# A change to a kernel

A Trainium2 kernel in raw Bass. Each change is traced through the code before it is run; then its result is given, and at the end why.

## The inputs

From the reference program:

~~~python
D_MODEL = 1024
BATCH = 1
SEQ = 2048
DEPTH = 1
DEC_BATCH = 8
DEC_SEQ = 1
PAST_LEN = 16384
PAGE_SIZE = 128
ML_HEADS = 4
ML_DK = D_MODEL // 8
ML_DV = D_MODEL // 8
ML_WIDTH = ML_HEADS * ML_DV
ML_QK_WIDTH = ML_HEADS * ML_DK
ML_CHUNK = 128
CM_HEADS = 4
CM_HEAD_DIM = D_MODEL // 8
CM_WIDTH = CM_HEADS * CM_HEAD_DIM
CM_CHUNK = 128
MIX_WIDTH = ML_WIDTH + CM_WIDTH
IN_SIZES = (ML_QK_WIDTH, ML_QK_WIDTH, ML_WIDTH, ML_WIDTH, ML_HEADS, ML_HEADS, CM_WIDTH, CM_WIDTH)
N_IN = sum(IN_SIZES)
D_FF = -(-8 * D_MODEL // (3 * 256)) * 256
N_MOD = 6
EPS = 1e-6
kernel_name = "hybrid_mlstm_chunkmlp_decode_step"
_drawn_inputs = setup_inputs
def setup_inputs(seed: int = 0) -> dict:
    key = jax.random.key(seed)
    ks = jax.random.split(key, 24)
    f = jnp.float32
    nrm = lambda k_, s: jax.random.normal(k_, s, f)
    inp = {}
    inp['x_prompt'] = nrm(ks[0], (BATCH, SEQ, D_MODEL))
    inp['x_sample'] = nrm(ks[1], (DEC_BATCH, DEC_SEQ, D_MODEL))
    inp['c_prompt'] = nrm(ks[2], (BATCH, D_MODEL))
    inp['c_sample'] = nrm(ks[3], (DEC_BATCH, D_MODEL))
    inp['state_mlstm_C'] = 0.5 * nrm(ks[4], (DEPTH, DEC_BATCH, ML_HEADS, ML_DV, ML_DK))
    inp['state_mlstm_n'] = 0.5 * nrm(ks[5], (DEPTH, DEC_BATCH, ML_HEADS, ML_DK))
    inp['state_mlstm_m'] = nrm(ks[6], (DEPTH, DEC_BATCH, ML_HEADS))
    inp['w_ada'] = nrm(ks[7], (DEPTH, D_MODEL, N_MOD * D_MODEL)) * D_MODEL ** -0.5
    inp['b_ada'] = 0.02 * nrm(ks[8], (DEPTH, N_MOD * D_MODEL))
    inp['g_norm1'] = 1.0 + 0.05 * nrm(ks[9], (DEPTH, D_MODEL))
    inp['w_in'] = nrm(ks[10], (DEPTH, D_MODEL, N_IN)) * D_MODEL ** -0.5
    f_bias = jnp.broadcast_to(jnp.linspace(3.0, 6.0, ML_HEADS, dtype=f), (DEPTH, ML_HEADS))
    i_bias = 0.1 * nrm(ks[11], (DEPTH, ML_HEADS))
    inp['b_gate'] = jnp.concatenate([i_bias, f_bias + 0.05 * nrm(ks[12], (DEPTH, ML_HEADS))], axis=-1)
    inp['g_mlstm_head'] = 1.0 + 0.05 * nrm(ks[13], (DEPTH, ML_HEADS, ML_DV))
    inp['ln_v_g'] = 1.0 + 0.05 * nrm(ks[14], (DEPTH, CM_HEADS, CM_HEAD_DIM))
    inp['ln_v_b'] = 0.02 * nrm(ks[15], (DEPTH, CM_HEADS, CM_HEAD_DIM))
    inp['w_s'] = nrm(ks[16], (DEPTH, CM_HEADS, CM_CHUNK, CM_CHUNK)) * CM_CHUNK ** -0.5
    inp['b_s'] = 1.0 + 0.1 * nrm(ks[17], (DEPTH, CM_HEADS, CM_CHUNK))
    inp['w_out'] = nrm(ks[18], (DEPTH, MIX_WIDTH, D_MODEL)) * MIX_WIDTH ** -0.5
    inp['g_norm2'] = 1.0 + 0.05 * nrm(ks[19], (DEPTH, D_MODEL))
    inp['w_gate_up'] = nrm(ks[20], (DEPTH, D_MODEL, 2 * D_FF)) * D_MODEL ** -0.5
    inp['w_down'] = nrm(ks[21], (DEPTH, D_FF, D_MODEL)) * D_FF ** -0.5
    inp['g_final'] = 1.0 + 0.05 * nrm(ks[22], (D_MODEL,))
    return inp
def setup_inputs(seed=0):
    import zlib
    import numpy as np
    out = dict(_drawn_inputs(seed))
    spreads = {}
    factors = {'g_mlstm_head': 4.37, 'ln_v_b': 2.856}
    for name, (base, spread) in spreads.items():
        noise = np.random.default_rng([zlib.crc32(name.encode()), seed]).standard_normal(out[name].shape)
        drawn = base * np.exp(spread * noise) if base else spread * noise
        out[name] = __import__('jax').numpy.asarray(drawn.astype(out[name].dtype))
    for name, factor in factors.items():
        out[name] = (out[name] * factor).astype(out[name].dtype)
    return out
~~~

## The kernel

This version passes the check below. Parts that the changes do not touch are left out, as marked.

~~~python
from contextlib import ExitStack
import concourse.bass as bass
from concourse import mybir
F32 = mybir.dt.float32
F32R = mybir.dt.float32r
BF16 = mybir.dt.bfloat16
ALU = mybir.AluOpType
ACT = mybir.ActivationFunctionType
AX = mybir.AxisListType
P = 128
D = 1024
KT = D // P
SEQ = 2048
BLK = 512
NBLK = SEQ // BLK
TT = BLK // P
H = 4
# ... lines 18 to 20 left out
NB = 8
# ... lines 22 to 29 left out
EPS = 1e-6
QSCALE = float(P) ** -0.5
MASKED = -1.0e30
IN_COLS = [c0 + P * i for c0 in (V0, K0, Q0, S0, O0, U0) for i in range(H)]
N_WIN = len(IN_COLS)
N_OUT = KT
S_OUT = N_WIN
S_UP = S_OUT + N_OUT
S_DOWN = S_UP + 2 * FT
OUT_Q = KT // 2
DOWN_Q = FT // 2
N_DOWN = 2 * DOWN_Q
NSLAB = S_DOWN + N_DOWN
NORM_AT = (5, 7)
MAX_ROWS_AT = 9
PRE = [0, 1, 2, 3, "R1", 4, "V0", "R2", 5, "V1", "R3", 6, "V2", 7, "R4", "V3", 8, 9, "COL", 10, "WD", 11]
# ... lines 46 to 52 stand in the diff
SCANS_AT = 6
TH_IN = N_ADA
N_TH_IN = 7
TURN_AT = range(2, 2 + N_ADA - N_ADA0)
PR_G1, PR_G2, PR_HEAD, PR_LNG, PR_GF = 0, 8, 16, 20, 24
NPR = 32
class Signal:
    def __init__(self, sem, per=0, before=0):
        self.sem, self.per, self.before = sem, per, before
    def at(self, blk, n):
        return blk * self.per + (self.before + n)
def hybrid_step(nc, x_prompt, x_sample, c_prompt, c_sample, state_C, state_n, state_m, w_ada, b_ada,
# ... lines 65 to 68 left out
    with ctx:
        base = 16896
        def place(name, shape, dt, at):
            return nc.alloc_sbuf_tensor_at(name, shape, dt, offset=base + at)
# ... lines 73 to 90 left out
        work, WK = new("work", [P, 4, BLK], F32)
# ... lines 92 to 94 left out
        kb = 1024
        qT = place("qT", [P, H, BLK], F32, U)
        kT = place("kT", [P, H, BLK], F32, U + 8 * kb)
        vT = place("vT", [P, H, BLK], F32, U + 16 * kb)
        v_tm = place("v_tm", [P, TT, H, PN], F32, U + 24 * kb)
        V = U + 32 * kb + 512
        sigT = place("sigT", [P, H, BLK], F32, V)
        uT = place("uT", [P, H, BLK], F32, V + 8 * kb)
        vsT = place("vsT", [P, H, BLK], F32, V + 16 * kb)
        mix_hi = place("mix_hi", [P, 2 * H, BLK], F32R, V + 24 * kb)
        mix_lo = place("mix_lo", [P, 2 * H, BLK], F32R, V + 40 * kb)
        rows = place("rows", [P, 8, BLK], F32, V)
        s_mixp = place("s_mixp", [P, 2 * H, GRP], F32, U + 8 * kb)
        decay = place("decay", [P, TT, H, P], F32, V)
        vs_tm = place("vs_tm", [P, TT, H, P], F32, V + 24 * kb)
        hm = place("hm", [P, TT, H, P], F32, U + 16 * kb)
        E_sb = place("E_sb", [P, H, P], F32, X1)
        P_sb = place("P_sb", [P, H, P], F32, X1 + 2 * kb)
        vg = place("vg", [P, H, PN], F32, X1 + 4 * kb)
        k_tm = place("k_tm", [P, H, P], F32, X1 + 6 * kb + 128)
        col = place("col", [P, TT, P], F32, X1 + 8 * kb + 128)
        RT = place("RT", [P, BLK], F32, X1 + 10 * kb + 128)
        R1 = place("R1", [P, BLK], F32, X1 + 12 * kb + 128)
        CN, _ = new("CN", [P, H, PN], F32)
# ... lines 119 to 133 left out
        A2, _ = new("A2", [P, KT], F32)
        gb, _ = new("gb", [P, 1], F32)
        onecol, _ = new("onecol", [P, 1], F32)
        onerow, _ = new("onerow", [P, P], F32)
        zrow = last_row[0:H, :]
        half, _ = new("half", [P, 32], F32)
        dg, DG = new("dg", [P, TT, P], F32)
        junk = place("junk", [P, D], BF16, DG)
        up_junk = place("up_junk", [P, D], BF16, WK)
# ... lines 143 to 146 left out
        WD, _ = new("WD", [P, TT, H], F32)
        dd, _ = new("dd", [P, 4, H], F32)
        SS, _ = new("SS", [P, TT, H], F32)
# ... lines 150 to 152 left out
        MV, _ = new("MV", [P, TT, H, 2], F32)
# ... lines 154 to 178 left out
        ada_stage = [place(f"ada_stage{i}", [P, KT * BLK], F32, U + at * kb + 512) for i, at in enumerate((72, 56))]
        in_stage = [place(f"in_stage{i}", [P, KT * BLK], F32, U + at * kb) for i, at in enumerate((28, 72))]
        mod0 = place("mod0", [R, N_ADA0 * BLK], F32, X1 + 4 * kb)
        mod_ring = place("mod_ring", [R, 4, BLK], F32, U + 48 * kb + 512)
        proj_row = place("proj_row", [NB, BLK], F32, DG)
        proj = place("proj", [NB, 6 * HW], F32, U + 56 * kb + 512)
        mixTs = place("mixTs", [P, 2 * H, NB], F32, WK + 7 * kb + 768)
        prm = place("prm", [NPR, P], F32, HT + 27 * kb)
        C0 = place("C0", [P, NB, H, P], F32, U + 72 * kb + 512)
        hrow = place("hrow", [NB, D], F32, X1)
        g1b = place("g1b", [NB, D], F32, U)
        tmp0 = place("tmp0", [NB, D], F32, U + 4 * kb)
        qk_at = [[U + (48 + 2 * i) * kb + 512 for i in range(4)],
                 [U + 68 * kb + 512, U + 70 * kb + 512, WK, WK + 2 * kb], [X1 + 2 * i * kb for i in range(4)]]
        q_all = [place(f"q_all{b}", [P, HW], F32, qk_at[b // 2 % 3][b % 2]) for b in range(NB)]
        k_all = [place(f"k_all{b}", [P, HW], F32, qk_at[b // 2 % 3][2 + b % 2]) for b in range(NB)]
        lnrow = place("lnrow", [NB, 2, HW], F32, U + 60 * kb + 512)
        xs = place("xs", [R, D], F32, WK)
        dots = place("dots", [NB, HW], F32, DG)
        w_raw = place("w_raw", [P, H, P], F32, X1 + 12 * kb)
        gw_raw = place("gw_raw", [P, 2, KT, H], F32, HL + 14 * kb)
        lnb_lh = place("lnb_lh", [2, H, P], F32, X1)
        cmb_rh = place("cmb_rh", [2, H, P], F32, X1 + 2 * kb)
        n0 = place("n0", [NB, H, P], F32, U + 6 * kb)
        bcx = place("bcx", [NB, 4, H, NB], F32, WK + 7 * kb + 256)
        colq = place("colq", [P, 16, H, NB], F32, WK + 4 * kb)
        sm = {}
        sm_at = [WK + 6 * kb]
        for n, w in (("g", 8), ("pg", 8), ("bg", 8), ("nA", 4), ("e", 4), ("l", 4), ("lf", 4), ("mi", 4), ("m", 4),
                     ("m0", 4), ("em", 4), ("qk", 4), ("nq", 4), ("den", 4), ("den2", 4), ("quant", 16),
                     ("sums", 1), ("mean2", 1), ("r", 1), ("w00", 4), ("bs0", 4), ("mean", 4), ("var", 4),
                     ("rv", 4)):
            sm[n] = place("sm_" + n, [NB, w], F32, sm_at[0])
            sm_at[0] += 32 if w <= 8 else 64
        assert sm_at[0] <= WK + 7 * kb + 256
        assert base + top[0] <= 229344, top[0]
        gt1 = place("gt1", [P, D], F32, U)
# ... lines 216 to 222 left out
        SP_, EP_, N1, N2 = bank[4:8]
# ... lines 224 to 226 left out
        s_gu = N1[:, 0:FT * 2 * NB].rearrange("p (i u b) -> p i u b", u=2, b=NB)
        VST_BANK = [T[0], T[1], N1, N2]
        ML_BANK = [T[0], T[1], SP_, EP_]
        CMS_BANK = [SP_, EP_, N1, N2]
        NT_BANK = [SP_, EP_, N1, N2]
        FIRST_NORM_BANK = [EP_, G[0], SP_, N1, N2, T[0], G[1], T[1]]
        UP_NORM_BANK = [G[0], SP_, EP_, N1, N2, T[0], T[1], G[1]]
# ... lines 234 to 236 left out
        def sem(name):
            if name not in sems:
                sems[name] = ctx.enter_context(nc.semaphore(name))
            return sems[name]
        def signal(name, per, before=0):
# ... lines 242 to 246 left out
        evac = signal("evac", N_WIN + FT, 1)
# ... lines 248 to 293 left out
        num_done = signal("num_done", TT)
# ... lines 295 to 332 left out
        def thin_bank(t):
            return (G if t < N_ADA0 else (N1, N2) if t < N_ADA else T)[t % 2]
# ... lines 335 to 341 left out
        def _(sp):
# ... lines 343 to 363 left out
            def sample_loads(s):
# ... lines 365 to 379 left out
                for g in QK_LOADS.get(s, ()):
                    if g == 2:
                        sp.wait_ge(x1_free.sem, x1_free.at(NBLK - 1, 1))
                    if g == 3:
                        sp.wait_ge(sem("C_upd"), 2)
# ... lines 385 to 388 left out
            def window_loads(blk, last=False):
                for s in range(2, N_WIN):
# ... lines 391 to 455 left out
            with sp.Fori(0, NBLK - 1) as blk:
                sp_block(blk)
            sp_last(NBLK - 1)
            y_last = y_prompt[0].rearrange("(b i p) d -> b p i d", p=P, i=TT)[NBLK - 1]
            for i in range(TT):
                sp.wait_ge(sem("y_row"), i + 1)
                sp.wait_ge(y_left.sem, y_left.at(NBLK - 1, i + 1))
# ... lines 463 to 465 left out
        def _(pool):
# ... lines 467 to 478 left out
            def power(done, out, src, width, rows):
                pool.tensor_tensor(out, src, half[0:rows, 0:width], ALU.pow).then_inc(done, 1)
# ... lines 481 to 483 left out
            def root(blk, n):
                pool.wait_ge(ms.sem, ms.at(blk, MEANS[n]))
                power(rs.sem, rrt[:, :], msq[:, :], TT, P)
            def tile_root(blk, i):
                pool.wait_ge(ms.sem, ms.at(blk, i + 1))
                t = i % TT
                power(rs.sem, rrt[:, t:t + 1], msq[:, t:t + 1], 1, P)
# ... lines 491 to 497 left out
            power(sem("r1s"), sm["r"][:, :], sm["mean2"][:, :], 1, NB)
# ... lines 499 to 507 left out
            def heads_norm(blk, c):
                pool.wait_ge(ssm_done.sem, ssm_done.at(blk, c + 1))
                power(rml_done.sem, rml[:, c, :], SSm[:, c, :], H, P)
# ... lines 511 to 521 left out
            def samples_mixing():
                done = sem("hcm")
                pool.wait_ge(sem("vars"), 1)
                power(sem("rvs"), sm["rv"][:, :], sm["var"][:, :], H, NB)
# ... lines 526 to 531 left out
                pool.tensor_tensor(vs8, vs8, lnrow[:, 1, :], ALU.add).then_inc(done, 1)
                pool.wait_ge(done, 3)
                pool.tensor_tensor(by_head(q8), by_head(vs8), each_head(sm["w00"][:, :]), ALU.mult).then_inc(done, 1)
                pool.wait_ge(done, 4)
                pool.tensor_tensor(by_head(lnrow[:, 0, :]), by_head(q8), each_head(sm["bs0"][:, :]), ALU.add).then_inc(done, 1)
                pool.wait_ge(done, 5)
                pool.tensor_tensor(q8, lnrow[:, 0, :], u8, ALU.mult).then_inc(done, 1)
            def pool_block(blk, last):
                if last:
# ... lines 541 to 550 stand in the diff
                    else:
                        pool.wait_ge(b_done.sem, b_done.at(blk, c))
                    pool.wait_ge(vtm_done.sem, vtm_done.at(blk, c + 1))
                    wg = each_head(col[:, c, 96:96 + H], PN)
# ... lines 555 to 560 stand in the diff
                pool.wait_ge(lnv_done.sem, lnv_done.at(blk, 1))
                power(rln_done.sem, by_row(rln), by_row(lnv), TT * H, P)
                pool.wait_ge(rln_done.sem, rln_done.at(blk, 1))
                pool.wait_ge(lnv_done.sem, lnv_done.at(blk, 2))
                v = vs_tm[:, :, :, :].rearrange("p c h e -> p (c h) e")
                pool.tensor_tensor(v, v, each_head(by_row(rln)), ALU.mult).then_inc(vn_done.sem, 1)
                heads_norm(blk, TT - 1)
                for i in range(TT):
                    tile_root(blk, i)
# ... lines 570 to 603 left out
            def sample_root(n):
                pool.wait_ge(sem("s_mean"), n)
                power(sem("s_root"), s_r[:, :], s_ms[:, :], NB, P)
            with pool.Fori(0, NBLK - 1) as blk:
                pool_block(blk, False)
            pool_block(NBLK - 1, True)
            pool.wait_ge(sem("fin_out"), 48)
        @block.scalar
        def _(act):
# ... lines 613 to 654 left out
            def load_states(i):
                b = slice(i * (NB // 2), (i + 1) * (NB // 2))
                fetch("C_in", C0[:, b, :, :], state_C[0, b].rearrange("b h e d -> e b h d"))
            def for_samples(step):
                if step == "SG":
                    act.wait_ge(sem("proj_in"), 48)
                    act.activation(proj[:, GATE0:], proj[:, GATE0:], ACT.Gelu_apprx_tanh)\
                        .then_inc(sem("gelus"), 1)
                    act.wait_ge(sem("nAs"), 1)
                    act.activation(sm["e"][:, :], sm["nA"][:, :], ACT.Exp).then_inc(sem("logs"), 1)
                    act.wait_ge(sem("logs"), 1)
                    act.activation(sm["l"][:, :], sm["e"][:, :], ACT.Ln, bias=1.0).then_inc(sem("logs"), 1)
                elif step == "SW":
                    act.wait_ge(sem("wargs"), 1)
                    act.activation(sm["quant"][:, 4:12], sm["quant"][:, 4:12], ACT.Exp)\
                        .then_inc(sem("wexp"), 1)
                    act.activation(sm["em"][:, :], sm["m"][:, :], ACT.Exp, scale=-1.0)\
                        .then_inc(sem("wexp"), 1)
                    fetch("small_out", m_sample[0], sm["m"][:, :])
                elif step == "SC":
                    act.wait_ge(sem("oTs"), 1)
                    act.activation(colq[:, 10], colq[:, 1], ACT.Sigmoid).then_inc(sem("sigs"), 1)
                elif step == "SN":
                    act.wait_ge(sem("hcm"), 3)
                    fetch("thin_out", vs_sample[0].rearrange("b s h e -> (b s) (h e)"),
                          proj[:, GATE0 + S0 - U0:GATE0 + S0 - U0 + HW])
                    act.wait_ge(sem("C_upd"), NB)
                    fetch("thin_out", C_sample[0].rearrange("b h e d -> e b h d"), C0[:, :, :, :])
                elif step[0] == "C":
                    b = int(step[1])
                    act.wait_ge(sem("wv_set"), 1)
                    act.wait_ge(*qk_ready(b))
                    if b == 3:
                        act.wait_ge(sem("n_new"), 3)
                        fetch("small_out", n_sample[0], n0[:, :, :])
                    if b == NB - 1:
                        act.wait_ge(sem("small_out"), 32)
                    for h in range(H):
                        kh = k_all[b][:, h * P:(h + 1) * P]
                        ins = act.activation(kh, kh, ACT.Copy, scale=colq[:, 3, h, b:b + 1])
                    ins.then_inc(sem("vk_set"), 1)
            def split_hi(blk, s, used=True, j=0):
                act.wait_ge(raw_in[s % 2].sem, raw_in[s % 2].at(blk, 16 * (s // 2 + 1)) + j * 8)
                if used:
                    act.wait_ge(slab_used.sem, slab_used.at(blk, s - 1) + j)
                act.activation(w_hi[:, s % 2], raw[:, s % 2], ACT.Copy).then_inc(hi_done.sem, 1)
# ... lines 701 to 712 left out
            def mix_slab(blk, s):
                h = s % H
                dst, f, scale = [(vT, ACT.Copy, 1.0), (kT, ACT.Copy, 1.0), (qT, ACT.Copy, QSCALE),
                                 (vsT, ACT.Copy, 1.0), (sigT, ACT.Copy, 1.0),
                                 (uT, ACT.Gelu_apprx_tanh, 1.0)][s // H]
                if dst is sigT:
                    act.wait_ge(e_done.sem, e_done.at(blk, h + 1))
                act.wait_ge(slab_used.sem, slab_used.at(blk, s + 1))
                act.activation(dst[:, h, :], G[s % 2][:, :], f, scale=scale).then_inc(evac.sem, 1)
            def gate_log(blk):
                act.wait_ge(row_n.sem, row_n.at(blk, 1))
# ... lines 724 to 732 stand in the diff
                    act.activation(RT[96:96 + H, t], RT[0:H, t], ACT.Exp,
                                   bias=R1[0:H, (c + 1) * P - 1:(c + 1) * P])
                act.activation(RT[64:64 + H, :], rows[0:H, 7, :], ACT.Exp, scale=-1.0)\
                    .then_inc(rt_ready.sem, 1)
            def chunk_a(blk, c):
                act.wait_ge(ktr.sem, ktr.at(blk, c + 1))
                if c > 0:
                    act.wait_ge(b_done.sem, b_done.at(blk, c))
# ... lines 741 to 743 left out
                    act.wait_ge(p_ready.sem, p_ready.at(blk, c))
                for h in range(H):
                    ins = act.activation(E_sb[:, h, :], decay[:, c, h, :], ACT.Exp,
                                         bias=col[:, c, h:h + 1])
                ins.then_inc(e_done.sem, 1)
            def act_block(blk, last, first=False):
                for step in PRE + MIX:
                    if isinstance(step, int):
# ... lines 752 to 760 stand in the diff
                                .then_inc(sem("ss1s"), 1)
                        if first and step == 8:
                            fetch("gf_in", g_fin[:, :], g_final.rearrange("(o d) -> o d", o=1).broadcast_to([P, D]))
                        if first and step + N_ADA0 + 1 in range(N_ADA0 + 2, N_ADA):
                            load_ada(step + N_ADA0 + 1)
                        if last and step in (0, 2):
                            load_states(step // 2)
                        for piece in SAMPLES.get(step, ()) if last else ():
                            for_samples(piece)
                    elif step == "GV":
                        act.wait_ge(evac.sem, evac.at(blk, 4 * H))
                        act.activation(vsT[:, :, :], vsT[:, :, :], ACT.Gelu_apprx_tanh)\
                            .then_inc(gv_done.sem, 1)
                    elif step == "SO":
                        act.wait_ge(evac.sem, evac.at(blk, 5 * H))
                        act.activation(sigT[:, :, :], sigT[:, :, :], ACT.Sigmoid).then_inc(so_done.sem, 1)
# ... lines 777 to 783 stand in the diff
                        act.activation(v_tm[:, c, :, 0:P], T[c % 2].rearrange("p (h e) -> p h e", h=H),
                                       ACT.Copy).then_inc(vtm_done.sem, 1)
                    elif step[:-1] == "A":
                        chunk_a(blk, int(step[1]))
                for n in range(1, N_OUT + 1):
                    split_hi(blk, S_OUT + n)
                    if n == N_OUT - 1:
                        act.wait_ge(zadd.sem, zadd.at(blk, TT))
                        squares(blk, 0, x1, 0, BLK, 0)
                for i in range(TT):
                    act.wait_ge(zadd.sem, zadd.at(blk, TT + i + 1))
                    squares(blk, 0, x1, BLK, D, 1, rows=(i,))
                for k in range(KT):
                    norm_tile(blk, 0, k, A2, modT[:, 3 * KT:4 * KT])
                split_hi(blk, S_UP + 1)
                def gate_pairs(pair_i):
                    for u in range(2):
# ... lines 801 to 806 left out
                        split_hi(blk, S_UP + 2 + 2 * u, j=pair_i * 4)
# ... lines 808 to 810 left out
                        split_hi(blk, S_UP + 3 + 2 * u, j=pair_i * 4)
# ... lines 812 to 832 left out
                for n in range(N_DOWN):
# ... lines 834 to 836 left out
                    if n + 2 < N_DOWN + (not last):
                        split_hi(blk, S_DOWN + n + 2)
# ... lines 839 to 858 left out
                else:
                    split_hi(blk, NSLAB + 1)
                    act.wait_ge(zadd.sem, zadd.at(blk, 4 * TT))
                    squares(blk, 2, x1)
            split_hi(0, 0, used=False)
# ... lines 864 to 876 left out
            split_hi(0, 1, used=False)
            act_block(0, False, first=True)
            with act.Fori(1, NBLK - 1) as blk:
                act_block(blk, False)
            act_block(NBLK - 1, True)
# ... lines 882 to 887 left out
        def _(ve):
# ... lines 889 to 897 left out
                    ve.wait_ge(chain.sem, chain.at(at["blk"], at["n"]))
# ... lines 899 to 908 left out
            ve.memset(onerow[:, :], 1.0).then_inc(sem("constants_set"), 1)
# ... lines 910 to 914 left out
            def mean_square(blk, n):
                ve.wait_ge(squared.sem, squared.at(blk, {-1: 0, 1: 3 * TT, 2: 4 * TT}[n]))
                ve.tensor_scalar(msq[:, :], ssum[:, 0, :], 1.0 / D, EPS, ALU.mult, ALU.add).then_inc(ms.sem, 1)
                ve.wait_ge(rs.sem, rs.at(blk, MEANS[n]))
            def left_mean(blk, done):
                ve.wait_ge(squared.sem, squared.at(blk, done))
                link(ve.tensor_scalar(left_ms[:, :], ssum[:, 0, :], 1.0 / D, EPS, ALU.mult, ALU.add))
# ... lines 922 to 937 left out
            def sample_norm(sums, mean, root, gain):
                ve.wait_ge(sem(sums), 1)
                ve.tensor_scalar(sm["mean2"][:, :], sm["sums"][:, :], 1.0 / D, EPS, ALU.mult, ALU.add)\
# ... lines 941 to 981 left out
            def middle_columns():
# ... lines 983 to 989 left out
                link(ve.scalar_tensor_tensor(out=A2[:, :], in0=modT[:, 4 * KT:5 * KT], scalar=1.0,
# ... lines 991 to 1008 left out
            def spatial_constants(step):
# ... lines 1010 to 1012 left out
                elif step == 1:
                    ve.wait_ge(sem("small_ps"), 4)
                    ve.tensor_copy(cmb_rh[0:1, :, :], T[0][0:1, :]).then_inc(sem("small_set"), 1)
                elif step == 2:
# ... lines 1017 to 1022 left out
            sT, wiT, wgT, rdT = (colq[:, 12 + i] for i in range(4))
            vs8 = proj[:, GATE0 + S0 - U0:GATE0 + S0 - U0 + HW]
            def for_samples(step):
                if step == "SG":
# ... lines 1027 to 1035 left out
                elif step == "SW":
# ... lines 1037 to 1043 left out
                elif step == "SD":
# ... lines 1045 to 1060 left out
                elif step == "SC":
                    ve.wait_ge(sem("bc_ps"), 1)
                    ve.tensor_copy(colq[:, 12:16, :, :].rearrange("p a h b -> p (a h b)"), SP_[:, 128:128 + 4 * H * NB])
                    ve.wait_ge(sem("vo_ps"), 1)
                    ve.tensor_copy(colq[:, 0:2, :, :].rearrange("p a h b -> p (a h b)"), SP_[:, 0:2 * H * NB])\
                        .then_inc(sem("oTs"), 1)
                    ve.wait_ge(sem("oTs"), 1)
                    ve.tensor_tensor(colq[:, 3], colq[:, 0], wgT, ALU.mult).then_inc(sem("wv_set"), 1)
                elif step == "SV":
# ... lines 1070 to 1075 left out
                    ve.tensor_scalar(sm["var"][:, :], sm["mean"][:, :], 1.0 / P, EPS, ALU.mult, ALU.add)\
                        .then_inc(sem("vars"), 1)
                elif step == "ST":
                    ve.wait_ge(sem("hcm_ps"), 1)
                    ve.tensor_copy(mixTs[:, H:2 * H, :].rearrange("p h b -> p (h b)"), N2[:, 0:H * NB])\
                        .then_inc(sem("hcm_read"), 1)
                elif step == "SQ":
                    ve.wait_ge(sem("C_upd"), NB)
                    ve.tensor_tensor(colq[:, 4], colq[:, 0], sT, ALU.mult)
                    link(ve.scalar_tensor_tensor(out=colq[:, 5], in0=colq[:, 2], scalar=QSCALE, in1=wiT,
                                                 op0=ALU.mult, op1=ALU.mult))
                    link(ve.tensor_tensor(colq[:, 6], colq[:, 4], colq[:, 5], ALU.add))
                    link(ve.tensor_tensor(colq[:, 11], colq[:, 6], rdT, ALU.mult))
# ... lines 1089 to 1095 stand in the diff
                    ve.wait_ge(sem("sigs"), 1)
                    link(ve.tensor_tensor(colq[:, 6], colq[:, 11], colq[:, 9], ALU.mult))
                    for h in range(H):
                        ins = ve.scalar_tensor_tensor(out=mixTs[:, h, :], in0=colq[:, 6, h, :],
                                                      scalar=prmT[:, PR_HEAD + h:PR_HEAD + h + 1],
                                                      in1=colq[:, 10, h, :], op0=ALU.mult, op1=ALU.mult)
                    link(ins)
                    ve.wait_ge(sem("hcm_read"), 1)
                    link(ve.tensor_copy(s_mix[:, :, :], mixTs[:, :, :]))
                elif step[0] == "C":
# ... lines 1106 to 1109 left out
                    link(ve.tensor_tensor(q, C0[:, b], q, ALU.mult))
                    ve.tensor_reduce(colq[:, 2, :, b], q, AX.X, ALU.add)
                    ve.wait_ge(sem("vk_set"), b + 1)
                    for h in range(H):
                        ins = ve.scalar_tensor_tensor(out=C0[:, b, h, :], in0=C0[:, b, h, :],
                                                      scalar=colq[:, 13, h, b:b + 1], in1=k[:, h, :],
                                                      op0=ALU.mult, op1=ALU.add)
                    ins.then_inc(sem("C_upd"), 1)
# ... lines 1118 to 1141 left out
            def gate_scans(blk, last=False):
# ... lines 1143 to 1146 left out
                for c in range(TT):
                    t = slice(c * P, (c + 1) * P)
                    ins = ve.tensor_tensor_scan(rows[0:H, 5, t], onerow[0:H, :], rows[0:H, 2, t], 0.0,
# ... lines 1150 to 1152 left out
                if last:
                    split_lo(blk, SCANS_AT + 2)
                    for_samples("SC")
# ... lines 1156 to 1164 left out
            def gate_columns(blk):
                ve.wait_ge(col_ps.sem, col_ps.at(blk, 1))
                ve.tensor_copy(col[:, :, :], SP_[:, :]).then_inc(col_done.sem, 1)
                link(ve.tensor_copy(mst[0:H, 0:1], mst[0:H, TT:TT + 1]))
            def decays(blk):
                ve.wait_ge(wd_ps.sem, wd_ps.at(blk, 1))
                link(ve.tensor_copy(WD[:, :, :].rearrange("p c h -> p (c h)"), T[1][:, 0:TT * H]))
                ve.sem_inc(wd_done.sem, 1)
# ... lines 1173 to 1177 left out
            def chunk_b(blk, c):
# ... lines 1179 to 1181 left out
                link(ve.tensor_tensor(CN[:, :, :], CN[:, :, :], each_head(WD[:, c, :], PN), ALU.mult))
# ... lines 1183 to 1190 left out
                ve.sem_inc(num_done.sem, 1)
# ... lines 1192 to 1199 left out
                ve.tensor_scalar(SSm[:, c, :], SS[:, c, :], 1.0 / P, EPS, ALU.mult, ALU.add)\
                    .then_inc(ssm_done.sem, 1)
            def vs_stats(blk):
# ... lines 1203 to 1211 left out
                ve.tensor_scalar(lnv[:, :, :], MV[:, :, :, 1], EPS, None, ALU.add).then_inc(lnv_done.sem, 1)
# ... lines 1213 to 1261 left out
            def down_tiles(blk, j, ending=False):
# ... lines 1263 to 1268 left out
                for i in range(TT):
# ... lines 1270 to 1275 left out
                    if not ending:
                        continue
                    if i > 0:
                        tile_mean(blk, 3 * TT, i - 1)
                    if i == 1:
                        sample_residual(N1, 2 + FT // 2, 3, s_x1[:, :, :], s_x2[:, :, :])
# ... lines 1282 to 1295 left out
            handlers = {"R1": gate_sum, "COL": gate_columns, "WD": decays,
# ... lines 1297 to 1316 left out
            def sample_mean(n):
# ... lines 1318 to 1321 left out
                ve.tensor_scalar(s_ms[:, :], s_sum[:, :], 1.0 / D, EPS, ALU.mult, ALU.add)\
# ... lines 1323 to 1341 left out
            def ve_block(blk, last, first=False):
                at["blk"], at["n"] = blk, 0
                for step in PRE + MIX:
                    if isinstance(step, int):
                        if step + 2 <= N_WIN and not (last and step == SCANS_AT):
# ... lines 1347 to 1349 left out
                        if first:
# ... lines 1351 to 1353 left out
                            if step == 2:
                                link(sample_norm("ss1s", "ms1s", "r1s", g1b[:, :]))
                                modulate(0, 1, "h1s")
                            if N_ADA0 <= step + 3 < N_ADA:
                                modulation(step + 3)
                            if step == 4:
                                sample_columns("h1T_ps", "h1T_set")
                            if step == 8:
# ... lines 1362 to 1378 stand in the diff
                        chunk_b(blk, int(step[1]))
                    elif step[:-1] == "CU":
                        if last and step == "CU0":
                            sample_operands()
                        gate_u(blk, int(step[2]))
                for n in range(1, N_OUT + 1):
                    if n < N_OUT:
                        split_lo(blk, S_OUT + n)
# ... lines 1387 to 1406 left out
                def gate_tile(i):
                    split_lo(blk, S_UP + 1, j=i * 2)
                    ve.wait_ge(evac.sem, evac.at(blk, N_WIN + 1) + i)
# ... lines 1410 to 1450 left out
            with ve.Fori(1, NBLK - 1) as blk:
                ve_block(blk, False)
            ve_block(NBLK - 1, True)
# ... lines 1454 to 1456 left out
        def _(pe):
            mm = pe.matmul
# ... lines 1459 to 1464 left out
            def thin(t, lhs, rows, n):
# ... lines 1466 to 1468 left out
                for k in range(KT):
                    g = 32 * (k % COLS)
                    ins = mm(thin_bank(t)[g:g + rows, 0:n], lhs[:, k, :], st[:, k, :], start=k < COLS,
# ... lines 1472 to 1479 left out
            def spatial_constants(step):
# ... lines 1481 to 1486 left out
                elif step == 1:
                    pe.wait_ge(sem("small_set"), 4)
                    mm(T[0][0:1, :], onecol[:, :], wT[:, :, :].rearrange("s h t -> s (h t)"), start=True, stop=True)\
                        .then_inc(sem("small_ps"), 1)
                elif step == 2:
                    pe.wait_ge(sem("small_set"), 5)
                    pe.wait_ge(sem("cmb_in"), 32)
                    for h in range(H):
                        ins = mm(T[0][:, h * P:(h + 1) * P], lnb_lh[:, h, :], cmb_rh[:, h, :], start=True, stop=True)
                    ins.then_inc(sem("small_ps"), 1)
                elif step == 3:
                    pe.wait_ge(sem("small_set"), 6)
            def first_norm(ks):
                for k in ks:
                    for i in range(TT):
                        ins = mm(FIRST_NORM_BANK[k][:, i * P:(i + 1) * P], x_sb[:, i, k * P:(k + 1) * P],
# ... lines 1503 to 1546 left out
            def for_samples(step):
                if step == "SG":
                    pe.wait_ge(sem("proj_in"), 48)
                    for i, c0 in enumerate((V0, O0)):
                        for h in range(H):
                            ins = pe.transpose(SP_[:, (i * H + h) * NB:(i * H + h + 1) * NB],
                                               proj[:, c0 + h * P:c0 + (h + 1) * P], ident[0:NB, 0:NB])
                    ins.then_inc(sem("vo_ps"), 1)
                elif step == "SC":
                    pe.wait_ge(sem("bcx_set"), 1)
                    mm(SP_[:, 128:128 + 4 * H * NB], onerow[0:NB, :],
                       bcx[:, :, :, :].rearrange("p a h b -> p (a h b)"), start=True, stop=True)\
                        .then_inc(sem("bc_ps"), 1)
                elif step == "ST":
                    pe.wait_ge(sem("hcm"), 6)
                    for h in range(H):
                        ins = pe.transpose(N2[:, h * NB:(h + 1) * NB], proj[:, Q0 + h * P:Q0 + (h + 1) * P], ident[0:NB, 0:NB])
# ... lines 1564 to 1570 stand in the diff
                for n, (k, r) in enumerate(tiles):
                    if before_tile is not None:
                        before_tile(k)
                    last = n == len(tiles) - 1
                    mm(out, w_lo[:, slot, k, :], rhs_hi[:, r, :], start=start and n == 0, stop=False)
                    mm(out, w_hi[:, slot, k, :], rhs_lo[:, r, :], start=False, stop=False)
                    ins = mm(out, w_hi[:, slot, k, :], rhs_hi[:, r, :], start=False, stop=stop and last)
                return ins
            every = [(k, k) for k in range(KT)]
            def raw_ready(blk, s, j=0):
                pe.wait_ge(raw_in[s % 2].sem, raw_in[s % 2].at(blk, 16 * (s // 2 + 1)) + j)
            def sample_columns(ps, slot, rows):
                for k in range(KT):
                    g = GRP * (k % 4)
                    ins = mm(ps[g:g + GRP, :], rows[:, k, :], raw[:, slot, k, :], start=k < 4, stop=k >= 4,
                             tile_position=(0, g))
                ins.then_inc(sem("s_read"), 1)
            def sample_pairs(ps, slot, rows, k0, j, start, stop):
                x = pairs(raw, slot)
                for k in range(2):
                    for n in range(2):
                        g = GRP * (2 * k + n)
                        ins = mm(ps[g:g + GRP, j * 2 * P:(j + 1) * 2 * P], rows[:, k0 + k, :],
                                 x[:, k, n * 2 * P:(n + 1) * 2 * P], start=start, stop=stop, tile_position=(0, g))
                ins.then_inc(sem("s_read"), 1)
            def sample_turn(out, evicted):
                pe.wait_ge(sem("s_evict"), evicted)
                for n in range(KT):
                    j, r = divmod(n, 4)
                    c = j * 2 * P + (r % 2) * P
                    ins = mm(out[:, n * NB:(n + 1) * NB], s_ev[:, c:c + P], ssel[:, 1 + r // 2, :], start=True,
                             stop=True)
                ins.then_inc(sem("s_turn"), 1)
            def sample_turn_up(i):
                pe.wait_ge(sem("s_evict"), i + 2)
                for c in range(4):
                    ins = mm(N1[:, bass.ds(i * (4 * NB) + c * NB, NB)], s_ev[:, c * P:(c + 1) * P], ssel[:, 0, :],
                             start=True, stop=True)
                ins.then_inc(sem("s_turn"), 1)
            def tile_product(out, slot, x_hi, x_lo, k0, i, start, stop, before_k=None):
                lo, hi = pairs(w_lo, slot), pairs(w_hi, slot)
                t = slice(i * P, (i + 1) * P)
                for k in range(2):
                    if before_k is not None:
                        before_k(k0 + k)
                    mm(out, x_hi[:, k0 + k, t], lo[:, k, :], start=start and k == 0, stop=False)
                    mm(out, x_lo[:, k0 + k, t], hi[:, k, :], start=False, stop=False)
                    ins = mm(out, x_hi[:, k0 + k, t], hi[:, k, :], start=False, stop=stop and k == 1)
                return ins
            def sample_sum(out):
                pe.wait_ge(sem("s_sq"), sums_done[0] + 1)
                mm(out[:, 0:KT * NB], onerow[:, :], s_sq[:, :, :].rearrange("p k b -> p (k b)"), start=True,
# ... lines 1623 to 1627 left out
            def up_norm(blk, last):
                def turn(i, ks):
                    for k in ks:
                        if i == 0 and k in (0, 5, 6, 7):
                            pe.wait_ge(out_read.sem, out_read.at(blk, TT + {0: 1, 5: 2, 6: 3, 7: 4}[k]))
                        ins = mm(UP_NORM_BANK[k][:, i * P:(i + 1) * P], x1[:, i, k * P:(k + 1) * P], dg[:, i, :],
# ... lines 1634 to 1654 left out
            def first_products():
                slab_ready(0, 0)
                for k in range(KT):
# ... lines 1658 to 1661 left out
                    mm(EP_[:, :], gw[:, w], hT_lo[:, k, :], start=k == 0, stop=False)
                    ins = mm(EP_[:, :], gw[:, w], hT_hi[:, k, :], start=False, stop=k == KT - 1)
# ... lines 1664 to 1667 left out
            def gates(blk):
                pe.wait_ge(h32.sem, h32.at(blk, 0))
                for k in range(KT):
                    w = slice(H * k, H * k + P)
                    pe.wait_ge(h_ready.sem, h_ready.at(blk, k + 1 - KT))
                    mm(EP_[:, :], gw[:, w], hT_lo[:, k, :], start=k == 0, stop=False)
                    ins = mm(EP_[:, :], gw[:, w], hT_hi[:, k, :], start=False, stop=k == KT - 1)
# ... lines 1675 to 1680 left out
            def decays(blk):
                pe.wait_ge(col_done.sem, col_done.at(blk, 1))
                pe.wait_ge(vtm_done.sem, vtm_done.at(blk, TT))
                mm(T[1][:, 0:TT * H], last_row[:, :], col[:, :, 32:32 + H], start=True, stop=True)\
                    .then_inc(wd_ps.sem, 1)
# ... lines 1686 to 1696 left out
            def chunk_a(blk, c):
# ... lines 1698 to 1701 left out
                else:
                    pe.wait_ge(ct_done.sem, ct_done.at(blk, c))
                    pe.wait_ge(num_done.sem, num_done.at(blk, c))
# ... lines 1705 to 1709 left out
                for h in range(H):
                    ins = mm(SP_[:, h * P:(h + 1) * P], kT[:, h, t], qT[:, h, t], start=True, stop=True)
                ins.then_inc(a_done.sem, 1)
            def chunk_b(blk, c):
# ... lines 1714 to 1717 left out
                for h in range(H):
                    mm(PV[:, h // 2, h % 2, :], P_sb[:, h, :], v_tm[:, c, h, :], start=True, stop=True)
                pe.wait_ge(ct_done.sem, ct_done.at(blk, c))
                for h in range(H):
                    mm(QC[:, h // 2, h % 2, :], qT[:, h, t], CN[:, h, :], start=True, stop=True)
                pe.wait_ge(vg_done.sem, vg_done.at(blk, c + 1))
                pe.wait_ge(ktm_done.sem, ktm_done.at(blk, c + 1))
                for h in range(H):
                    ins = mm(KV[:, h // 2, h % 2, :], k_tm[:, h, :], vg[:, h, :], start=True, stop=True)
                ins.then_inc(b_done.sem, 1)
            def vs_tokens(blk):
                pe.wait_ge(gv_done.sem, gv_done.at(blk, 1))
                pe.wait_ge(ct_done.sem, ct_done.at(blk, 3))
                pe.wait_ge(num_done.sem, num_done.at(blk, 3))
                for c in range(TT):
                    by_tokens(vstr, vsT, c, VST_BANK[c])
            def spatial(blk):
                pe.wait_ge(vn_done.sem, vn_done.at(blk, 1))
                pe.wait_ge(num_done.sem, num_done.at(blk, TT))
                for h in range(H):
                    for c in range(TT):
                        ins = mm(CMS_BANK[h][:, c * P:(c + 1) * P], vs_tm[:, c, h, :], wT[:, h, :],
# ... lines 1740 to 1749 left out
            def mix_slab(blk, s):
                slab_ready(blk, s)
                if s == 0:
                    pe.wait_ge(out_read.sem, out_read.at(blk, 0))
                pe.wait_ge(evac.sem, evac.at(blk, max(s - 1, 0)))
                product(G[s % 2][:, :], s % 2, hT_hi, hT_lo, every).then_inc(slab_used.sem, 1)
# ... lines 1756 to 1760 left out
            handlers = {"R1": gates, "COL": columns, "WD": decays, "VST": vs_tokens, "CMS": spatial,
                        "ML": finish_heads}
            def pe_block(blk, last, first=False):
# ... lines 1764 to 1767 left out
                for step in PRE + MIX:
                    if isinstance(step, int):
                        if not (first and step == 0):
                            mix_slab(blk, step)
                        if first:
                            modulation(step)
                        for piece in SAMPLES.get(step, ()) if last else ():
                            for_samples(piece)
                    elif step in ("COL", "WD", "VST", "CMS", "ML"):
                        handlers[step](blk)
                    elif step[0] == "V":
                        v_tokens(blk, int(step[1]))
                    elif step[0] == "A":
                        chunk_a(blk, int(step[1]))
                    elif step[0] == "B":
                        chunk_b(blk, int(step[1]))
                pe.wait_ge(evac.sem, evac.at(blk, N_WIN - 1))
                for n in range(N_OUT):
# ... lines 1786 to 1795 left out
                    for i in range(TT):
                        ready = None
                        if n == 0 and i == TT - 1:
                            pe.wait_ge(evac.sem, evac.at(blk, N_WIN))
# ... lines 1800 to 1816 left out
                def up_four(half_i, begin):
                    for pair in range(2):
                        slabs, n = half_i * 4, half_i * 2
                        for u in range(2):
# ... lines 1821 to 1829 left out
                            if u == 0:
                                pe.wait_ge(evac.sem, evac.at(blk, N_WIN + pair) + n)
# ... lines 1832 to 1860 left out
                for n in range(N_DOWN):
# ... lines 1862 to 1870 left out
                    for i in range(TT):
# ... lines 1872 to 1883 left out
                        if last and n == N_DOWN - 1 and i == 1:
                            sample_turn(N1, 2 + FT // 2)
# ... lines 1886 to 1895 left out
            with pe.Fori(1, NBLK - 1) as blk:
                pe_block(blk, False)
            pe_block(NBLK - 1, True)
# ... lines 1899 to 1926 left out
~~~

## The check

Each version is built for the chip and then run in the instruction-level simulator with its race detector on. The run must end, and the outputs must be finite and agree with the reference within bounds. A version can fail by a data race, a semaphore race, a deadlock, NaN or inf, wrong values, a read of memory that it has not written, or a refusal by the build. The simulator fills memory that was never written with NaN and refuses most reads of bytes that still belong to an earlier tile. The race detector takes semaphore waits and drains, with what follows from them, as order. Queue order serves between TensorE's matmuls and transposes, except in the row-tile case below; on another engine it does not order a compute instruction's write after an earlier compute instruction's read, whatever the distance. It also counts as data races, when nothing orders them, two engines on one PSUM bank and 32-partition quadrant, reads included; two matmuls from different row tiles of one tiling mode into one bank and quadrant; and two Pool instructions in which different Q7 cores both read or both write the same 16 partitions, the cores being counted from each operand's start partition. A wait on an engine's compute instruction covers its earlier compute instructions. Most reads of SBUF or PSUM bytes last written under another tensor's name are refused, padding included.

## Change 1, to the kernel above

~~~diff
--- before.py
+++ after.py
@@ -46,7 +46,9 @@
 MIX = ["A0", 12, "B0", 13, "A1", 14, "B1", 15, "A2", "GV", 16, "B2", 17, "VST", 18, "A3", 19, "SO", "B3",
        20, "CMS", "CU0", 21, "CU1", "ML", 22, "CU2", 23, "CU3"]
 SAMPLES = {2: ("SG", "SV"), 3: ("SW",), 4: ("SD",), 6: ("SC",), 7: ("C0", "C1"), 8: ("C2", "C3"),
-           9: ("C4", "C5"), 10: ("C6", "C7", "SQ"), 11: ("ST", "SN"), 12: ("SX",)}
+           9: ("C4", "C5"), 10: ("C6", "C7"), 11: ("ST",), 13: ("SN",)}
+VECTOR_SAMPLES = {2: ("SG", "SV"), 3: ("SW",), 4: ("SD",), 7: ("C0", "C1"), 8: ("C2",), 9: ("C3", "C4"),
+                  10: ("C5", "C6"), 11: ("ST",), "A0": ("C7", "SQ"), 13: ("SN",), "A2": ("SX",)}
 QK_LOADS = {4: (0,), 5: (1,), 7: (2,), 11: (3,)}
 N_ADA = NMOD * D // BLK
 N_ADA0 = 4
@@ -541,10 +543,6 @@
                     samples_mixing()
                     samples_state()
                 mask_decay(blk, 0)
-                if last:
-                    pool.wait_ge(sem("msml"), 1)
-                    power(sem("rmls"), colq[:, 9].rearrange("p h b -> p (h b)"),
-                          colq[:, 8].rearrange("p h b -> p (h b)"), H * NB, P)
                 for c in range(TT):
                     if c == 0:
                         pool.wait_ge(col_done.sem, col_done.at(blk, 1))
@@ -555,6 +553,10 @@
                     pool.tensor_tensor(vg[:, :, :], v_tm[:, c], wg, ALU.mult).then_inc(vg_done.sem, 1)
                     if c < TT - 1:
                         mask_decay(blk, c + 1)
+                    if last and c == 0:
+                        pool.wait_ge(sem("msml"), 1)
+                        power(sem("rmls"), colq[:, 9].rearrange("p h b -> p (h b)"),
+                              colq[:, 8].rearrange("p h b -> p (h b)"), H * NB, P)
                     if c > 0:
                         heads_norm(blk, c - 1)
                 by_row = lambda a: a[:, :, :].rearrange("p c h -> p (c h)")
@@ -724,9 +726,12 @@
                 act.activation(rows[0:H, 3, :], rows[0:H, 2, :], ACT.Exp).then_inc(row_e.sem, 1)
                 act.wait_ge(row_e.sem, row_e.at(blk, 1))
                 act.activation(rows[0:H, 4, :], rows[0:H, 3, :], ACT.Ln, bias=1.0).then_inc(row_l.sem, 1)
-            def gate_weights(blk):
+            def gate_weights(blk, last):
                 act.wait_ge(row_m.sem, row_m.at(blk, 1))
                 for c in range(TT):
+                    if last and c == TT // 2:
+                        mix_slab(blk, 8)
+                        split_hi(blk, 10)
                     t = slice(c * P, (c + 1) * P)
                     act.activation(RT[32:32 + H, t], rows[0:H, 6, t], ACT.Exp, scale=-1.0,
                                    bias=mst[0:H, c:c + 1])
@@ -752,9 +757,10 @@
                         if first and step == N_WIN // 2:
                             act.wait_ge(sem("gates_out"), 64)
                             act.wait_ge(sem("modT_ps"), 1 + N_ADA - N_ADA0)
-                        mix_slab(blk, step)
-                        if step + 2 <= N_WIN:
-                            split_hi(blk, step + 2)
+                        if not (last and step == 8):
+                            mix_slab(blk, step)
+                            if step + 2 <= N_WIN:
+                                split_hi(blk, step + 2)
                         if first and step == 0:
                             act.wait_ge(sem("xs_in"), 16)
                             act.activation(tmp0[:, :], xs[0:NB, :], ACT.Square, accum_out=sm["sums"][:, :])\
@@ -777,7 +783,7 @@
                     elif step == "R2":
                         gate_log(blk)
                     elif step == "R4":
-                        gate_weights(blk)
+                        gate_weights(blk, last)
                     elif step[:-1] == "V":
                         c = int(step[1])
                         act.wait_ge(vtr.sem, vtr.at(blk, c + 1))
@@ -1089,7 +1095,7 @@
                     ve.tensor_tensor(colq[:, 7], colq[:, 11], colq[:, 11], ALU.mult).then_inc(sem("sqml"), 1)
                 elif step == "SN":
                     ve.wait_ge(sem("ssml_ps"), 1)
-                    ve.tensor_scalar(colq[:, 8].rearrange("p h b -> p (h b)"), N1[:, 0:H * NB], 1.0 / P, EPS,
+                    ve.tensor_scalar(colq[:, 8].rearrange("p h b -> p (h b)"), N1[:, 3 * P:3 * P + H * NB], 1.0 / P, EPS,
                                      ALU.mult, ALU.add).then_inc(sem("msml"), 1)
                 elif step == "SX":
                     ve.wait_ge(sem("rmls"), 1)
@@ -1362,17 +1368,24 @@
                                 middle_columns()
                             if step == 10:
                                 last_columns()
-                        for piece in SAMPLES.get(step, ()) if last else ():
-                            if piece != "SC":
-                                for_samples(piece)
+                        if last and step == 8:
+                            gate_columns(blk)
+                        if last and step == 10:
+                            decays(blk)
+                        for piece in VECTOR_SAMPLES.get(step, ()) if last else ():
+                            for_samples(piece)
                     elif step == "R3":
                         gate_scans(blk, last)
+                    elif last and step in ("COL", "WD"):
+                        continue
                     elif step in handlers:
                         if last and step == "VST":
                             ve.wait_ge(sem("thin_out"), 32)
                         handlers[step](blk)
                     elif step[0] == "A":
                         chunk_a(blk, int(step[1]))
+                        for piece in VECTOR_SAMPLES.get(step, ()) if last else ():
+                            for_samples(piece)
                         if step == "A3":
                             vs_center(blk)
                     elif step[0] == "B":
@@ -1564,7 +1577,7 @@
                     ins.then_inc(sem("hcm_ps"), 1)
                 elif step == "SN":
                     pe.wait_ge(sem("sqml"), 1)
-                    mm(N1[:, 0:H * NB], onerow[:, :], colq[:, 7].rearrange("p h b -> p (h b)"), start=True,
+                    mm(N1[:, 3 * P:3 * P + H * NB], onerow[:, :], colq[:, 7].rearrange("p h b -> p (h b)"), start=True,
                        stop=True).then_inc(sem("ssml_ps"), 1)
             pe.sem_inc(slab_used.sem, 1)
             def product(out, slot, rhs_hi, rhs_lo, tiles, start=True, stop=True, before_tile=None):
~~~

### Trace

1. The hunks in order.
 - `SAMPLES`: SQ leaves step 10 and SN moves from 11 to 13, for PE and ScalarE. A new `VECTOR_SAMPLES` spreads VectorE's pieces: C2 at 8, C3/C4 at 9, C5/C6 at 10, C7/SQ at A0, SN at 13, SX at A2.
 - Pool: the `msml` wait and the `rmls` power move from before the chunk loop to after the c=0 `vg` and `mask_decay(blk, 1)`.
 - ScalarE: `gate_weights` takes `last`. `mix_slab(8)` and `split_hi(10)` run inside it, and step 8 skips them.
 - VectorE and PE: the ssml sum moves in bank N1 from columns 0..31 to 384..415.
 - VectorE: `gate_columns` runs at step 8 and `decays` at step 10; the COL and WD steps are skipped in the last block. VectorE's `SC` filter goes, and `SC` is absent from the new table.

2. Does ScalarE deadlock at `mix_slab(blk, 8)` inside R4? It waits `slab_used.at(blk, 9)`, so PE must do slab 8. PRE puts V2, 7, R4, V3, 8. PE at 8 needs the high half of 8 (ScalarE step 6), the low half of 8 (`split_lo(blk, SCANS_AT + 2)` in the scans), and `evac.at(blk, 7)`, which covers slabs 0..6. ScalarE has issued step 7 by then. PE's V3 needs an earlier `T` bank, freed by V1. All of these precede R4's middle, and evac and hi_done counts keep their slab order, 8 then 9 and 10 then 11. No cycle shows here.

3. Does VectorE block at step 8 in `gate_columns`? `col_ps` comes from PE's COL, after PE's slab 9. Slab 9 needs the low half from VectorE step 7 and the high half from ScalarE step 7, both earlier. At step 10, `decays` waits `wd_ps`. PE needs slab 10, whose low half is split at VectorE step 8 before `gate_columns`, and whose high half is the moved `split_hi(10)`. It also needs `vtm_done` TT, from V3 after R4. This closes.

4. The C pieces: ScalarE keeps C2/C3 at 8, C4/C5 at 9, C6/C7 at 10. VectorE's order is still C0..C7, so the `vk_set` counts b+1 match. The b=6,7 load waits `C_upd` 2, which C1 gives at step 7. VectorE's C7 after `chunk_a(0)` needs nothing from a later VectorE step. SQ waits `C_upd` 8, which follows C7. No cycle.

5. SN and SX counts: SQ raises `sqml` at A0, PE sums at 13, VectorE raises `msml` at 13. Pool's c=0 `vg` no longer stands behind `msml`, so PE's B0 gets `vg_done` 1 and VectorE reaches 13. Pool then gives `rmls`, and SX waits it at A2. `mask_decay(blk, 1)` stands before the wait, so A1 is not held. Closed.

6. Was the old order carrying any memory reuse? The layout places `q_all`/`k_all` of b=4,5 (b//2%3 = 2) at X1, X1+2kb, X1+4kb, X1+6kb. `E_sb` is at X1, `P_sb` at X1+2kb, `vg` at X1+4kb (to 6kb+16), `k_tm` at X1+6kb+128. So `k_all4` lies under `vg` and `k_all5` under `vg`'s tail and `k_tm`.

7. Before the change, Pool waited `msml` before its c=0 `vg`; that value follows SQ's `ve.wait_ge(sem("C_upd"), NB)`, hence C4 and C5. Now Pool's printed waits for c=0 are `col_done.at(blk, 1)` and `vtm_done.at(blk, 1)`. `col_done` is raised by `gate_columns` at VectorE step 8, while C4 runs at step 9 and C5 at step 10. `vtm_done` 1 is V0, earlier still. So Pool may write `vg` while C4 still has to read `in1=k[:, h, :]` from `k_all4`. The bodies of `samples_state` and `mask_decay` are left out; a wait in them could cover this, but none is printed.

8. ScalarE likewise: SN at step 11 held `act.wait_ge(sem("C_upd"), NB)` before A0. It now comes at 13, after A0. `E_sb` is written at A0 over `q_all4`; the printed wait there is `ktr`. VectorE's step 10 `decays` could cover C4 if PE waits `wd_done` (that line is left out), but C5 stands after `decays`. The writer of `k_tm` is left out, so the overlap with `k_all5` cannot be settled from it.

9. Now N1 at step 13. PE's order is A0, 12, B0, 13, then `mm(N1[:, 3 * P:3 * P + H * NB], ...)`. Legality is fine: 32 fp32 columns end at 416, inside 512. Columns 384.. look chosen to miss a chunk product in the same bank: heads sit two to a bank in `PV[:, h // 2, h % 2, :]`, `QC` and `KV`, and two rows of a little over 128 columns end below 384. The three products need six banks; with G held by the window slabs, the remaining six are T, SP_, EP_, N1 and N2. The definitions are left out, but this count puts one of the three in N1.

10. Is PE's write ordered after VectorE's `chunk_b(0)` reads of that bank? PE waits `sqml` (raised at A0, before VectorE's B0), the low half of slab 13 (VectorE step 11) and `evac` for slabs before 12 (ScalarE). `num_done.at(blk, c)` is awaited only in `chunk_a` for c=1, after step 13. So VectorE may be reading N1 for chunk 0 while PE writes columns 384..415. The Trainium skill's PSUM page says TensorE and VectorE collide on one bank and 32-partition quadrant even at disjoint columns. Different columns therefore do not help.

11. The other side: VectorE's SN read of N1 waits `ssml_ps` and precedes `chunk_a(1)` on its queue, whose product PE's `chunk_b(1)` needs. The later write is ordered by that. ST in N2 is at PE step 11, with its VectorE read at 11; SN at 11 formerly preceded A0, which is why N1 was quiet then.

12. Step 3 touches one more point: `SC` on VectorE is still called in the scans, `for_samples("SC")`, so dropping the filter loses nothing. Values stay the same where order holds.

13. Ranking: no deadlock or wrong count is found. Two orders have vanished: Pool's `vg` over `k_all4` before C4/C5 on VectorE, and PE's ssml write in N1 beside VectorE's `chunk_b(0)` reads. Both are accesses with no printed wait between them, and in each the change removed the wait or moved the access across it. The forecast is a data race; unseen waits or bank definitions are the only thing that could save it.

Verdict before the run: it fails with a data race (chance of passing: 14 in 100).

### Result

The version read memory that it had not written, or went out of bounds.

~~~text
RuntimeError: Attempt to read data for sbuf tensor k_all4_165 (id: 122) accessed memory that's potentially conflicting with
  - vg_77 (line 74, 
~~~

## Trying a fix

Step 7 found it: the message, cut after `vg_77 (line 74, `, refuses a `k_all4_165` read because Pool's `vg` came first. Pool must await `C_upd` 6. ScalarE lost that order for X1 and for slabs 12 and 13 over `q_all6`, `q_all7`; step 10's N1 order is restored too.

~~~diff
--- before.py
+++ after.py
@@ -547,4 +547,6 @@
                     if c == 0:
                         pool.wait_ge(col_done.sem, col_done.at(blk, 1))
+                        if last:
+                            pool.wait_ge(sem("C_upd"), 6)
                     else:
                         pool.wait_ge(b_done.sem, b_done.at(blk, c))
@@ -758,4 +760,6 @@
                             act.wait_ge(sem("gates_out"), 64)
                             act.wait_ge(sem("modT_ps"), 1 + N_ADA - N_ADA0)
+                        if last and step in (11, 13):
+                            act.wait_ge(sem("C_upd"), 7 if step == 11 else NB)
                         if not (last and step == 8):
                             mix_slab(blk, step)
@@ -1578,4 +1582,6 @@
                 elif step == "SN":
                     pe.wait_ge(sem("sqml"), 1)
+                    pe.wait_ge(ct_done.sem, ct_done.at(NBLK - 1, 1))
+                    pe.wait_ge(num_done.sem, num_done.at(NBLK - 1, 1))
                     mm(N1[:, 3 * P:3 * P + H * NB], onerow[:, :], colq[:, 7].rearrange("p h b -> p (h b)"), start=True,
                        stop=True).then_inc(sem("ssml_ps"), 1)
~~~

Pool's `vg` now follows C5, ScalarE's A0 and slab 12 follow C6, and slab 13 follows C7, which needs only A0's `e_done`. PE's N1 sum follows VectorE's B0, which stands before its SN. No printed line closes a cycle. The main risk is `colq`, kept inside `work` until A2: left-out chunk lines may write there. Another is where `ct_done` is raised, also left out. Chance of passing: 66 in 100.

The patched version read memory that it had not written, or went out of bounds.

~~~text
RuntimeError: Attempt to read data for sbuf tensor colq_178 (id: 135) accessed memory that's potentially conflicting with
  - work_57 (line 74, 
~~~

### A second try, on top of the first

The refusal of `k_all4` is gone, and a fault it hid now shows: a read of `colq_178` meets bytes held by `work_57`; the message is cut after `(line 74, `. `colq` stands at `WK + 4 * kb`, inside `work`, which starts at `WK`. Before the change, SQ, SN and SX bracketed A0 on VectorE and ended at step 12, before B0; A0 therefore likely spares `colq`. The change put SN at 13, behind B0, and SX at A2, behind B1, so a left-out line of `chunk_b` likely writes `work` first. SN and SX have to finish before VectorE's B0. Step 12 also keeps C7 and SQ after A0. PE's N1 sum then precedes B0: the added `num_done` and `ct_done` waits must go, and PE must await `msml` before reusing N1.

~~~diff
--- before.py
+++ after.py
@@ -47,7 +47,7 @@
        20, "CMS", "CU0", 21, "CU1", "ML", 22, "CU2", 23, "CU3"]
 SAMPLES = {2: ("SG", "SV"), 3: ("SW",), 4: ("SD",), 6: ("SC",), 7: ("C0", "C1"), 8: ("C2", "C3"),
-           9: ("C4", "C5"), 10: ("C6", "C7"), 11: ("ST",), 13: ("SN",)}
+           9: ("C4", "C5"), 10: ("C6", "C7"), 11: ("ST",), 12: ("SN",)}
 VECTOR_SAMPLES = {2: ("SG", "SV"), 3: ("SW",), 4: ("SD",), 7: ("C0", "C1"), 8: ("C2",), 9: ("C3", "C4"),
-                  10: ("C5", "C6"), 11: ("ST",), "A0": ("C7", "SQ"), 13: ("SN",), "A2": ("SX",)}
+                  10: ("C5", "C6"), 11: ("ST",), "A0": ("C7", "SQ"), 12: ("SN", "SX")}
 QK_LOADS = {4: (0,), 5: (1,), 7: (2,), 11: (3,)}
 N_ADA = NMOD * D // BLK
@@ -1582,8 +1582,7 @@
                 elif step == "SN":
                     pe.wait_ge(sem("sqml"), 1)
-                    pe.wait_ge(ct_done.sem, ct_done.at(NBLK - 1, 1))
-                    pe.wait_ge(num_done.sem, num_done.at(NBLK - 1, 1))
                     mm(N1[:, 3 * P:3 * P + H * NB], onerow[:, :], colq[:, 7].rearrange("p h b -> p (h b)"), start=True,
                        stop=True).then_inc(sem("ssml_ps"), 1)
+                    pe.wait_ge(sem("msml"), 1)
             pe.sem_inc(slab_used.sem, 1)
             def product(out, slot, rhs_hi, rhs_lo, tiles, start=True, stop=True, before_tile=None):
~~~

VectorE now ends its use of `colq` and `mixTs` before B0, as before the change, and PE's B0 waits until VectorE has read N1. The chain `sqml`, `ssml_ps`, `msml`, `rmls` needs slab 12, the early `vg` and `mask_decay(blk, 1)`, none of which visibly needs VectorE's B0. A wait inside `mask_decay` could still close a cycle, and another overlay moved by the early `gate_columns` or `decays` could show. Chance of passing: 72 in 100.

The patched version passed the check.

The run confirms that the patches together pass; not run on a chip. They cure both refusals but give up SN's and SX's later places, and PE's B0 awaits `msml`. No run tested the slab waits or the N1 order alone. The step 13 wait is now spare: ScalarE's SN at 12 awaits `C_upd` NB. "needs only A0's `e_done`" is false: C7 also waits `vk_set` 8, and VectorE's A0 lines are left out. `chunk_b` writing `work` was a guess.

## Why change 1 failed

The check refuses most reads of bytes last written under another tensor's name, so an unordered overlay can end as a refusal. Pool's early `msml` wait, which follows SQ's `C_upd` NB, had protected `k_all4`. The same rule decided the second fault: SX at step 12 had closed `colq`'s life before B0. On a chip (not run), the Trainium skill's rule that only semaphores order engines leaves C4 free to use `vg` values.

The trace in hindsight. Step 7 found the first fault and rested it on the right waits, but step 13 filed it as a data race. With `gate_columns` ahead of C2, C3 and C4, Pool's write came first, as the message shows, and the check refuses such a read.

Step 4 closed the C pieces on counts alone. `vsT` lies at V + 16 kb = U + 48 kb + 512, the address of `q_all6`, and its four heads cover `q_all6`, `q_all7`, `k_all6` and `k_all7`. ScalarE's old SN wait at step 11 kept slab 12 off them; moved to 13, it came after slabs 12 and 13 were evacuated. In the patched version ScalarE waits `C_upd` 7 before slab 11 and NB before slab 13.

Step 5 closed SN and SX on counts too, and step 6 looked at X1 alone. `colq` lies inside `work`, from WK + 4 kb to WK + 6 kb, and the change carried its uses past B0. The second message bears that overlay out; the line that writes `work` is left out.

The N1 conflict of step 10 rests on bank definitions that are left out. The first run stopped before PE's sum, and the second had waits against the conflict, so no run showed it. The patched version takes the sum before B0 and makes PE wait `msml` before it goes on.

To carry over. When a semaphore wait, a buffer's use or a write over its bytes is moved or removed, list each buffer sharing the written bytes and find which wait orders the write after that buffer's last use. If none does, this check may refuse the read or report a data race.
